# A change to a kernel

A Trainium2 kernel in raw Bass for eight cores. Each change is traced through the code before it is run; then its result is given, and at the end why.

## The inputs

From the reference program:

~~~python
D_MODEL = 1024
BATCH = 1
SEQ = 512
DEPTH = 1
CONV_GROUPS = 8
ATTN_HEADS = 8
HEAD_DIM = D_MODEL // (CONV_GROUPS + ATTN_HEADS)
CONV_WIDTH = CONV_GROUPS * HEAD_DIM
ATTN_WIDTH = ATTN_HEADS * HEAD_DIM
MIX_WIDTH = CONV_WIDTH + ATTN_WIDTH
IN_WIDTH = 3 * CONV_WIDTH + 3 * ATTN_WIDTH
CONV_K = 3
MOBA_BLOCK = 256
MOBA_TOPK = 3
ATTN_Q_CHUNK = 64
PEER_HEADS = 8
PEER_NKEYS = 128
PEER_N_EXPERTS = PEER_NKEYS * PEER_NKEYS
PEER_DKEY = 256
PEER_TOPK = 16
PEER_TOKEN_CHUNK = 128
NORM_EPS = 1e-6
NEG_INF = -1e30
kernel_name = "hybrid_conv_moba_peer_block"
_drawn_inputs = setup_inputs
def setup_inputs(seed: int = 0) -> dict:
    key = jax.random.key(seed)
    ks = jax.random.split(key, 16)
    D = D_MODEL
    def nrm(k, shape, scale):
        return jax.random.normal(k, shape, jnp.float32) * scale
    return {
        "x": nrm(ks[0], (BATCH, SEQ, D), 1.0),
        "c": nrm(ks[1], (BATCH, D), 1.0),
        "ada_w": nrm(ks[2], (DEPTH, D, 6 * D), 0.5 * D ** -0.5),
        "ada_b": nrm(ks[3], (DEPTH, 6 * D), 0.02),
        "mix_pre_gain": 1.0 + nrm(ks[4], (DEPTH, D), 0.02),
        "mix_post_gain": 1.0 + nrm(ks[5], (DEPTH, D), 0.02),
        "w_in": nrm(ks[6], (DEPTH, D, IN_WIDTH), D ** -0.5),
        "conv_w": nrm(ks[7], (DEPTH, CONV_K, CONV_WIDTH), CONV_K ** -0.5),
        "group_gain": 1.0 + nrm(ks[8], (DEPTH, MIX_WIDTH), 0.02),
        "w_out": nrm(ks[9], (DEPTH, MIX_WIDTH, D), MIX_WIDTH ** -0.5),
        "ffn_pre_gain": 1.0 + nrm(ks[10], (DEPTH, D), 0.02),
        "ffn_post_gain": 1.0 + nrm(ks[11], (DEPTH, D), 0.02),
        "peer_wq": nrm(ks[12], (DEPTH, D, PEER_HEADS * PEER_DKEY), D ** -0.5),
        "peer_keys": nrm(ks[13], (DEPTH, PEER_HEADS, 2, PEER_NKEYS, PEER_DKEY // 2), (PEER_DKEY // 2) ** -0.5),
        "peer_u": nrm(ks[14], (DEPTH, PEER_N_EXPERTS, D), D ** -0.5),
        "peer_v": nrm(ks[15], (DEPTH, PEER_N_EXPERTS, D), D ** -0.5),
    }
def setup_inputs(seed=0):
    import zlib
    import numpy as np
    out = dict(_drawn_inputs(seed))
    spreads = {}
    factors = {}
    for name, (base, spread) in spreads.items():
        noise = np.random.default_rng([zlib.crc32(name.encode()), seed]).standard_normal(out[name].shape)
        drawn = base * np.exp(spread * noise) if base else spread * noise
        out[name] = __import__('jax').numpy.asarray(drawn.astype(out[name].dtype))
    for name, factor in factors.items():
        out[name] = (out[name] * factor).astype(out[name].dtype)
    return out
~~~

## The kernel

This version passes the check below. Parts that the changes do not touch are left out, as marked.

~~~python
from contextlib import ExitStack
import numpy as np
import concourse.bass as bass
from concourse import mybir
from concourse.alu_op_type import AluOpType as ALU
ACT = mybir.ActivationFunctionType
F32 = mybir.dt.float32
F16 = mybir.dt.float16
BF16 = mybir.dt.bfloat16
U32 = mybir.dt.uint32
AX = mybir.AxisListType
CORES = 8
P = 128
D = 1024
T = 512
OWN = T // CORES
HALO = 2
KC = D // P
TT = T // P
BANK = 512
HD = 64
HEADS = 8
PAIRS = HEADS // 2
CONV = 512
HALF = D // 2
GROUPS = D // HD
PH = 8
PG = PH // 2
NK = 128
K16 = 16
EPS = 1e-6
NEG = -1e30
LOG_EXP_TABLES = 6
W_SCALE = 256.0
PG1, PG1P, PGG, PG2, PG2P, PB, PC, PL, NPAR = 0, 8, 16, 24, 32, 40, 88, 96, 97
SH1, SC1, GT1, SH2, SC2, GT2 = (8 * j for j in range(6))
SLOT = 2048
STREAM = ([("ada", SC1), ("ada", SH1), ("k", 0), ("v", 0), ("ada", SC1 + 2), ("ada", SH1 + 2),
           ("ada", SC1 + 4), ("ada", SH1 + 4), ("k", 1), ("v", 1), ("ada", SC1 + 6), ("ada", SH1 + 6)]
          + [("gb", 0), ("q", 0), ("gb", 1), ("q", 1)] + [("ada", GT1 + 2 * j) for j in range(4)]
          + [("gc", 0), ("gc", 1), ("hx", 0), ("hx", 1)] + [("ada", SC2 + 2 * j) for j in range(4)]
          + [("wout", j) for j in (0, 2, 1, 3)] + [("ada", SH2 + 2 * j) for j in range(4)]
          + [("wq", j) for j in (0, 4, 1, 5, 2, 6, 3, 7)] + [("ada", GT2 + 2 * j) for j in range(4)])
WIN_COL = {"gb": 0, "gc": 512, "hx": 1024, "q": 1536, "k": 2048, "v": 2560}
SLOT_AT = {s: n for n, s in enumerate(STREAM)}
RING = 12
ADA_SEEN = list(np.cumsum([2 * (kind == "ada") for kind, _ in STREAM]))
W_SEEN = list(np.cumsum([kind != "ada" for kind, _ in STREAM]))
ROWS = PG * 2 * K16
PQ_COLS = (slice(0, 2 * P), slice(2 * P, 4 * P), slice(4 * P, 8 * P))
PQ_HEADS = ((0,), (1,), (2, 3))
GRING = 2 * RING
class Chain:
    def __init__(self, eng, sem):
        self.eng, self.sem, self.n = eng, sem, 0
    def mark(self, ins):
        self.n += 1
        ins.then_inc(self.sem, 1)
        return self.n
    def settle(self, n=None):
        self.eng.wait_ge(self.sem, self.n if n is None else n)
    def link(self, ins):
        self.mark(ins)
        self.settle()
def build(nc, xT, par, conv_row, mask_row, keys, stream, u, v, out):
    with ExitStack() as ctx:
        def sb(name, shape, dt=F32):
            return ctx.enter_context(nc.sbuf_tensor(name, shape, dt))
        def sem(name):
            return ctx.enter_context(nc.semaphore(name))
        psum = ctx.enter_context(nc.psum_tensor("psum", [P, 8 * BANK], F32))
        def bank(b, n=1):
            return psum[:, BANK * b:BANK * (b + n)]
        ring = sb("ring", [P, RING, SLOT])
        hT = sb("hT", [P, KC, T])
        sq = sb("sq", [P, 2, T])
# ... lines 77 to 94 left out
        twins = sb("twins", [P, P])
# ... lines 96 to 102 left out
        conv_u = sb("conv_u", [P, 4, CONV])
# ... lines 104 to 121 left out
        top_v = sb("top_v", [P, 2, K16])
        top_i = sb("top_i", [P, 2, K16], U32)
        top_f = sb("top_f", [P, 2, K16])
        work = sb("work", [P, 2, NK])
        cand, cand2 = conv_w[:, 0, 0:256], conv_w[:, 0, 256:512]
        hot = conv_w[:, 1, 0:256].rearrange("p (h k a) -> p h k a", h=2, a=K16)
        best_v = sb("best_v", [P, PG, K16])
        best_p = sb("best_p", [P, K16], U32)
        rank = sb("rank", [P, 2, K16], U32)
        sel = sb("sel", [P, 2, K16])
        row_idx = sb("row_idx", [P, PG, K16], U32)
        neg_best = sb("neg_best", [P, PG])
        gate = sb("gate", [P, PG, K16])
        gate_sum = sb("gate_sum", [P, PG])
        dots = sb("dots", [P, PG, K16])
        gelu = sb("gelu", [P, PG, K16])
        w_row = sb("w_row", [P, PG, K16])
        w_diag = conv_u[:, :, :].rearrange("p a b -> p (a b)").rearrange("p (r k t) -> p r k t", r=2, k=K16)
        s_x = [sem(f"x_in{j}") for j in range(KC // 2)]
        s_par, s_conv_in, s_mask, s_keys = (sem(n) for n in ("params_in", "conv_taps_in", "mask_in", "keys_in"))
        s_slot = [sem(f"slot_in{j}") for j in range(RING)]
        s_const = sem("consts_ready")
        s_silu = sem("silu_ready")
        s_spread = sem("consts_spread")
        s_siluc = sem("silu_rows_ready")
        s_taps = sem("conv_taps_ready")
        s_own = sem("own_x_ready")
# ... lines 149 to 195 left out
        s_h2T = sem("h2T_ready")
        s_twin = sem("h2_twinned")
        s_qdone = sem("first_peer_q_done")
        s_pq = sem("peer_q_ready")
        s_pqtr = sem("peer_q_transposed")
        s_pqT = sem("peer_qT_ready")
        s_ps = sem("peer_scores_ready")
        s_idx = sem("row_indices_ready")
        s_gate = sem("gate_exp_ready")
        s_gath = [sem(f"row_in{j}") for j in range(GRING)]
        s_dot = sem("dot_ready")
        s_gelu = sem("gelu_ready")
        s_wd = sem("weights_ready")
        s_vacc = sem("v_row_added")
        s_fin = sem("out_ready")
        s_out = sem("out_stored")
        s_dve = sem("dve_chain")
        s_act = sem("act_chain")
        s_pool = sem("pool_chain")
        def landed(eng, kind, j):
            n = SLOT_AT[(kind, j)]
            eng.wait_ge(s_slot[n % RING], 16 * (n // RING + 1))
            return ring[:, n % RING, :]
        def low_part(w):
            return w[:, 0:SLOT // 2].bitcast(F16)
        def row_buffer(n):
            n %= GRING
            return ring[:, n // 2, D * (n % 2):D * (n % 2) + D]
        def row_in(eng, n):
            eng.wait_ge(s_gath[n % GRING], 16 * (n // GRING + 1))
            return row_buffer(n)
        def gather_number(g, which, k):
            return (2 * g + which) * K16 + k
        KEY_BANK, VALUE_BANK, ATT_BANK, PROB_BANK = (4, 5, 6, 7), (0, 1, 2, 3), (0, 1, 2, 3), (0, 1, 2, 3)
        SILU_BANK, TAP_BANK, OWN_BANK = 1, (3, 4, 5), 6
        STAT_BANK, GBQ_BANK, QT_BANK, GC_BANK, HX_BANK, CONV_BANK, PV_BANK = 0, 4, 5, 6, 7, 4, 5
        YT_BANK, MIX_BANK, SUM_BANK, ROW_BANK, H2T_BANK, TWIN_BANK = (6, 7), 4, 5, (0, 1, 2, 3), 6, 0
        PQ_BANK, PQT_BANK, SCORE_BANK, V_BANK, LAST_SUM_BANK = (4, 7, 3), (2, 6, 2), (5, 4, 7, 2), 6, 5
        block = ctx.enter_context(nc.Block())
        @block.sync
        def _(sp):
            for j in range(KC // 2):
                sp.dma_start(hT[:, 2 * j:2 * j + 2, :], xT[:, 2 * j:2 * j + 2, :]).then_inc(s_x[j], 16)
            for n, (kind, j) in enumerate(STREAM):
                if n >= RING:
                    if STREAM[n - RING][0] == "ada":
                        sp.wait_ge(s_ada, int(ADA_SEEN[n - RING]))
                    else:
                        sp.wait_ge(s_wused, int(W_SEEN[n - RING]))
                sp.dma_start(ring[:, n % RING, :], stream[n]).then_inc(s_slot[n % RING], 16)
                if (kind, j) == ("ada", GT1 + 6):
                    sp.dma_start(keys_sb[:, :, :], keys).then_inc(s_keys, 16)
            sp.wait_ge(s_fin, 1)
            sp.dma_start(out[:, 0:HALF // 2], tmp[:, 0:HALF // 2]).then_inc(s_out, 16)
            sp.wait_ge(s_out, 32)
        @block.gpsimd
        def _(pool):
            ch = Chain(pool, s_pool)
            ch.link(pool.memset(ones[:, :], 1.0))
            ch.link(pool.memset(eps_sb[:, :], EPS))
            ch.link(pool.memset(q_blk[:, :, :], 0.0))
            ch.link(pool.memset(ident[:, :], 0.0))
            ch.link(pool.affine_select(out=ident[:, :], in_=ident[:, :], compare_op=ALU.not_equal, fill=1.0,
                                       base=0, pattern=[[-1, P]], channel_multiplier=1))
            for a in range(2):
                ch.link(pool.tensor_tensor(out=twins[:, OWN * a:OWN * a + OWN], in0=ident[:, 0:OWN],
                                           in1=ident[:, OWN:P], op=ALU.add))
            ch.link(pool.tensor_copy(twins_bf[:, :], twins[:, :]))
            pool.iota(iota16[:, :], pattern=[[1, K16]], base=0, channel_multiplier=0,
                      allow_small_or_imprecise_dtypes=True).then_inc(s_const, 1)
            ch.link(pool.memset(ones_bf[:, :], 1.0))
            ch.link(pool.memset(later[:, :], 0.0))
            ch.link(pool.affine_select(out=later[:, :], in_=later[:, :], compare_op=ALU.is_ge, fill=NEG,
                                       base=0, pattern=[[-1, OWN]], channel_multiplier=1))
            pool.tensor_copy(later_bf[:, :], later[:, :]).then_inc(s_later, 1)
            for j in range(KC // 2):
                pool.wait_ge(s_x[j], 16)
            pool.wait_ge(s_rstd, 1)
            pool.wait_ge(s_spread, 3)
            for kc in range(KC):
                if kc == 2:
                    pool.wait_ge(s_vlo, 1)
                pool.tensor_tensor(out=hT[:, kc, :], in0=hT[:, kc, :], in1=rstd[:, :], op=ALU.mult
                                   ).then_inc(s_xr, 1)
            for n in range(ROWS):
                g, which, k = n // (2 * K16), n // K16 % 2, n % K16
                if which == 0 and k % 8 == 0:
                    pool.wait_ge(s_idx, 2 * g + k // 8 + 1)
                if n < GRING:
                    last = len(STREAM) - RING + n // 2
                    if STREAM[last][0] == "ada":
                        pool.wait_ge(s_ada, int(ADA_SEEN[last]))
                    else:
                        pool.wait_ge(s_wused, int(W_SEEN[last]))
                else:
                    m = n - GRING
                    pool.wait_ge(s_vacc if m // K16 % 2 else s_dot, m // (2 * K16) * K16 + m % K16 + 1)
                pool.indirect_dma_start(out=row_buffer(n), out_offset=None, in_=v if which else u,
                                        in_offset=bass.IndirectOffsetOnAxis(ap=row_idx[:, g, k:k + 1], axis=0)
                                        ).then_inc(s_gath[n % GRING], 16)
        @block.scalar
        def _(act):
            ch = Chain(act, s_act)
            tmp_sq = h2[:, :]
            def log_exp_tables():
                act.add_instruction(mybir.InstLoadActFuncSet(
                    name=nc.get_next_instruction_name(), engine=mybir.EngineType.Activation, ins=[], outs=[],
                    act_func_set_id=LOG_EXP_TABLES))
            def inverse_root(dst, src, width):
                ch.link(act.activation(dst, src, ACT.Ln, bias=eps_sb[0:dst.shape[0], :], scale=1.0 / width))
                return act.activation(dst, dst, ACT.Exp, scale=-0.5)
            act.dma_start(par_sb[:, :], par).then_inc(s_par, 16)
            act.dma_start(taps_row.rearrange("p t n -> p (t n)"), conv_row).then_inc(s_conv_in, 16)
            act.dma_start(mask_sb[:, :], mask_row).then_inc(s_mask, 16)
            act.wait_ge(s_par, 16)
            act.activation(silu_col[:, :], par_sb[:, PC:PC + KC], ACT.Silu).then_inc(s_silu, 1)
# ... lines 312 to 328 left out
            def modulate(kc):
                act.wait_ge(s_xr, kc + 1)
                act.wait_ge(s_hmod, kc // 2 + 1)
                if kc >= 2:
                    act.wait_ge(s_hlo, kc - 1)
                    act.wait_ge(s_hown, kc - 1)
                h32 = sq[:, kc % 2, :]
                act.activation(h32, hT[:, kc, :], ACT.Identity, bias=mod[:, SH1 + kc:SH1 + kc + 1],
                               scale=mod[:, SC1 + kc:SC1 + kc + 1]).then_inc(s_h32, 1)
                act.wait_ge(s_h32, kc + 1)
                act.activation(h_hi[:, kc, :], h32, ACT.Copy).then_inc(s_hhi, 1)
                act.activation(h_own[:, kc, :], h32[:, 0:OWN + HALO], ACT.Copy).then_inc(s_hown, 1)
            def weight_high(kind, half):
                act.activation(w_hi[kind][:, half, :], landed(act, kind, half), ACT.Copy, scale=W_SCALE
                               ).then_inc(s_whi, 1)
# ... lines 344 to 356 left out
            for j in range(TT):
                act.activation(kT[:, j, :], bank(KEY_BANK[j]), ACT.Copy, scale=1.0 / W_SCALE).then_inc(s_kT, 1)
            act.wait_ge(s_wused, 4)
            for j in range(TT):
                act.activation(v_tok[:, j, :], bank(VALUE_BANK[j]), ACT.Copy, scale=1.0 / W_SCALE).then_inc(s_v, 1)
            act.wait_ge(s_wused, 8)
            act.activation(gbq_sb[OWN:P, :], bank(GBQ_BANK)[OWN:P, :], ACT.Copy, scale=HD ** -0.5).then_inc(s_gbq, 1)
            act.activation(gbq_sb[0:OWN, :], bank(GBQ_BANK)[0:OWN, :], ACT.Copy).then_inc(s_gbq, 1)
            act.wait_ge(s_qtr, 1)
# ... lines 366 to 368 left out
            for hp in range(PAIRS):
                act.wait_ge(s_nmax, hp + 1)
                act.activation(probs[:, hp, :], bank(ATT_BANK[hp]), ACT.Exp, bias=negmax[:, hp:hp + 1],
                               accum_out=psums[:, hp:hp + 1]).then_inc(s_exp, 1)
            act.wait_ge(s_wused, 10)
            act.activation(gc_sb[0:OWN + HALO, :], bank(GC_BANK)[0:OWN + HALO, :], ACT.Copy).then_inc(s_gc, 1)
# ... lines 375 to 380 left out
            inverse_root(gsum[:, :], gsum[:, :], HD).then_inc(s_grstd, 1)
            def modulation_row(r):
                act.wait_ge(s_row, r + 1)
                act.activation(rows[:, r, :], bank(ROW_BANK[r]), ACT.Copy).then_inc(s_rowev, 1)
            def token_norm(r, src, sum_bank):
                act.activation(tmp_sq, src, ACT.Square, accum_out=norm[:, r:r + 1]).then_inc(s_half, 1)
                act.wait_ge(s_whole, r + 1)
                inverse_root(norm[:, r:r + 1], bank(sum_bank)[:, 0:1], D).then_inc(s_nrstd, 1)
# ... lines 389 to 393 left out
            token_norm(1, x_sb[:, :], SUM_BANK)
            modulation_row(2)
            act.wait_ge(s_h2tr, 1)
            act.activation(h2T[:, :, :, :].rearrange("p j a t -> p (j a t)"), bank(H2T_BANK), ACT.Copy
                           ).then_inc(s_h2T, 1)
            for j, cols in enumerate(PQ_COLS):
                n = cols.stop - cols.start
                if j == 0:
                    act.wait_ge(s_qdone, 1)
                else:
                    act.wait_ge(s_wused, 16 + 4 * j)
                act.activation(pq[:, cols], bank(PQ_BANK[j])[:, 0:n], ACT.Copy).then_inc(s_pq, 1)
                act.wait_ge(s_pqtr, j + 1)
                act.activation(pqT[:, cols], bank(PQT_BANK[j])[:, 0:n], ACT.Copy).then_inc(s_pqT, 1)
            for g in range(PG):
                act.wait_ge(s_idx, 2 * g + 2)
                act.activation(gate[:, g, :], best_v[:, g, :], ACT.Exp, bias=neg_best[:, g:g + 1],
                               accum_out=gate_sum[:, g:g + 1]).then_inc(s_gate, 1)
                if g == 0:
                    modulation_row(3)
                act.wait_ge(s_dot, (g + 1) * K16)
                act.activation(gelu[:, g, :], dots[:, g, :], ACT.Gelu_apprx_tanh).then_inc(s_gelu, 1)
            log_exp_tables()
            act.wait_ge(s_vacc, PG * K16)
            token_norm(2, bank(V_BANK), LAST_SUM_BANK)
            act.wait_ge(s_fin, 2)
            act.dma_start(out[:, HALF // 2:HALF], tmp[:, HALF // 2:HALF]).then_inc(s_out, 16)
        @block.vector
        def _(dve):
            ch = Chain(dve, s_dve)
            def ada_slot(first, silu=silu_c[:, :]):
                w = landed(dve, "ada", first)
                for j in range(2):
                    col = first + j
                    dve.tensor_tensor_reduce(out=w[:, D * j:D * j + D], in0=w[:, D * j:D * j + D],
                                             in1=silu, scale=1.0, scalar=0.0, op0=ALU.mult, op1=ALU.add,
                                             accum_out=mod[:, col:col + 1]).then_inc(s_ada, 1)
            def add_bias(col, n=8):
                dve.wait_ge(s_ada, int(ADA_SEEN[SLOT_AT[("ada", col + n - 2)]]))
                return dve.tensor_tensor(mod[:, col:col + n], mod[:, col:col + n], par_sb[:, PB + col:PB + col + n],
                                         ALU.add)
            def scale_of(col, gain, n=8):
                return dve.scalar_tensor_tensor(out=mod[:, col:col + n], in0=mod[:, col:col + n], scalar=1.0,
                                                in1=par_sb[:, gain:gain + n], op0=ALU.add, op1=ALU.mult)
            def gate_of(col, gain):
                return dve.tensor_tensor(mod[:, col:col + 8], mod[:, col:col + 8], par_sb[:, gain:gain + 8], ALU.mult)
# ... lines 440 to 446 left out
            def low_of_h(kc):
                dve.wait_ge(s_hhi, kc + 1)
                dve.tensor_tensor(h_lo[:, kc, :], sq[:, kc % 2, :], h_hi[:, kc, :], ALU.subtract).then_inc(s_hlo, 1)
            def weight_low(kind, half, done):
                w = landed(dve, kind, half)
                dve.wait_ge(s_whi, 2 * half + (1 if kind == "k" else 2))
                dve.scalar_tensor_tensor(out=low_part(w), in0=w, scalar=W_SCALE, in1=w_hi[kind][:, half, :],
                                         op0=ALU.mult, op1=ALU.subtract).then_inc(done, 1)
            dve.wait_ge(s_par, 16)
            dve.wait_ge(s_spread, 1)
# ... lines 457 to 505 left out
            def transposed(a):
                dve.wait_ge(s_ytr, a + 1)
                half = slice(KC // 2 * a, KC // 2 * a + KC // 2)
                dve.tensor_tensor(yT[:, half, :], bank(YT_BANK[a])[:, 0:PAIRS * OWN].rearrange("p (k t) -> p k t", t=OWN),
                                  par_sb[:, PGG:PGG + KC][:, half].unsqueeze(2).to_broadcast([P, KC // 2, OWN]),
                                  ALU.mult).then_inc(s_yT, 1)
            dve.wait_ge(s_conv, 1)
            dve.wait_ge(s_gbq, 2)
# ... lines 514 to 531 left out
            dve.scalar_tensor_tensor(out=x_sb[:, :], in0=tmp[:, :], scalar=norm[:, 0:1], in1=x_sb[:, :],
                                     op0=ALU.mult, op1=ALU.add).then_inc(s_x1, 1)
            ada_slot(SH2 + 6)
            add_bias(SH2).then_inc(s_mod, 1)
# ... lines 536 to 540 left out
            dve.scalar_tensor_tensor(out=h2[:, :], in0=tmp[:, :], scalar=norm[:, 1:2], in1=rows[:, 2, :],
                                     op0=ALU.mult, op1=ALU.add).then_inc(s_h2, 1)
            def top8(units, r):
                part = slice(8 * r, 8 * r + 8)
                def step(put, seen=None):
                    marks = []
                    for n, (vals, idx, src, left) in enumerate(units):
                        if seen is not None:
                            ch.settle(seen[n])
                        marks.append(ch.mark(put(vals, idx, left if r else src, src, left)))
                    return marks
# ... lines 552 to 557 left out
                ch.settle()
            def choose(g):
                dve.wait_ge(s_ps, g + 1)
                src = bank(SCORE_BANK[g])[:, 0:2 * NK]
                for r in range(2):
                    top8([(top_v[:, p, :], top_i[:, p, :], src[:, NK * p:NK * p + NK], work[:, p, :])
                          for p in range(2)], r)
                dve.tensor_copy(top_f[:, :, :], top_i[:, :, :])
                ch.link(dve.tensor_tensor(cand.rearrange("p (a b) -> p a b", a=K16),
                                          top_v[:, 0, :].unsqueeze(2).to_broadcast([P, K16, K16]),
                                          top_v[:, 1, :].unsqueeze(1).to_broadcast([P, K16, K16]), ALU.add))
                for r in range(2):
                    part = slice(8 * r, 8 * r + 8)
                    top8([(best_v[:, g, :], best_p[:, :], cand, cand2)], r)
                    if r == 0:
                        dve.tensor_scalar(neg_best[:, g:g + 1], best_v[:, g, 0:1], -1.0, None, ALU.mult)
                    dve.tensor_scalar(rank[:, 0, part], best_p[:, part], 4, None, ALU.logical_shift_right)
                    ch.link(dve.tensor_scalar(rank[:, 1, part], best_p[:, part], 15, None, ALU.bitwise_and))
                    ch.link(dve.tensor_tensor(hot, rank[:, :, part].unsqueeze(3).to_broadcast([P, 2, 8, K16]),
                                              iota16[:, :].unsqueeze(1).unsqueeze(1).to_broadcast([P, 2, 8, K16]),
                                              ALU.is_equal))
                    ch.link(dve.tensor_tensor(hot, hot, top_f[:, :, :].unsqueeze(2).to_broadcast([P, 2, 8, K16]),
                                              ALU.mult))
                    ch.link(dve.tensor_reduce(sel[:, :, part], hot, AX.X, ALU.add))
                    dve.scalar_tensor_tensor(out=row_idx[:, g, part], in0=sel[:, 0, part], scalar=float(NK),
                                             in1=sel[:, 1, part], op0=ALU.mult, op1=ALU.add).then_inc(s_idx, 1)
            def multiply(g):
                dve.wait_ge(s_twin, 2)
                for k in range(K16):
                    w = row_in(dve, gather_number(g, 0, k))
                    dve.tensor_tensor_reduce(out=w, in0=w, in1=bank(TWIN_BANK, 2), scale=1.0, scalar=0.0, op0=ALU.mult,
                                             op1=ALU.add, accum_out=dots[:, g, k:k + 1]).then_inc(s_dot, 1)
                dve.wait_ge(s_gate, g + 1)
                ch.link(dve.reciprocal(gate_sum[:, g:g + 1], gate_sum[:, g:g + 1]))
                dve.wait_ge(s_gelu, g + 1)
                ch.link(dve.scalar_tensor_tensor(out=w_row[:, g, :], in0=gelu[:, g, :], scalar=gate_sum[:, g:g + 1],
                                                 in1=gate[:, g, :], op0=ALU.mult, op1=ALU.mult))
                if g >= 2:
                    dve.wait_ge(s_vacc, (g - 1) * K16)
                dve.tensor_tensor(w_diag[:, g % 2, :, :], twins[:, 0:OWN].unsqueeze(1).to_broadcast([P, K16, OWN]),
                                  w_row[:, g, :].unsqueeze(2).to_broadcast([P, K16, OWN]), ALU.mult
                                  ).then_inc(s_wd, 1)
            choose(0)
            for j in range(4):
                ada_slot(GT2 + 2 * j)
            ch.link(add_bias(GT2))
            gate_of(GT2, PG2P).then_inc(s_mod, 1)
            choose(1)
            multiply(0)
            choose(2)
            multiply(1)
            choose(3)
            multiply(2)
            multiply(3)
            dve.wait_ge(s_rowev, 4)
            dve.wait_ge(s_half, 3)
            ch.link(dve.tensor_tensor(tmp[:, :], bank(V_BANK), rows[:, 3, :], ALU.mult))
            dve.wait_ge(s_nrstd, 3)
            for a in range(2):
                part = slice(HALF // 2 * a, HALF // 2 * a + HALF // 2)
                dve.scalar_tensor_tensor(out=tmp[:, part], in0=tmp[:, part], scalar=norm[:, 2:3], in1=x_sb[:, part],
                                         op0=ALU.mult, op1=ALU.add).then_inc(s_fin, 1)
        @block.tensor
        def _(pe):
            def project(kind, dst, lhs, kcs=range(KC)):
                for kc in kcs:
                    half, k = kc // 4, kc % 4
                    w = landed(pe, kind, half)
                    ins = pe.matmul(dst, lhs(kc), w[:, BANK * k:BANK * k + BANK], start=(kc == 0), stop=(kc == KC - 1))
                    if k == 3:
                        ins.then_inc(s_wused, 1)
            def project_half(first, second, half, dst, lhs, ks=range(4)):
                w = [landed(pe, kind, j) for kind, j in (first, second)]
                for k in ks:
                    kc = 4 * half + k
                    for a in range(2):
                        ins = pe.matmul(dst[OWN * a:OWN * a + OWN, :], lhs(kc), w[a][:, BANK * k:BANK * k + BANK],
                                        start=(kc == 0), stop=(kc == KC - 1))
                        if k == 3:
                            ins.then_inc(s_wused, 1)
            def spread_row(r, col):
                for j in range(KC // 2):
                    for a in range(2):
                        c = col + KC // 2 * a + j
                        ins = pe.matmul(bank(ROW_BANK[r])[OWN * a:OWN * a + OWN, P * j:P * j + P],
                                        mod[:, c:c + 1].to_broadcast([P, OWN]), ident[:, :], start=True, stop=True)
                ins.then_inc(s_row, 1)
            def add_halves(r, sum_bank):
                pe.wait_ge(s_half, r + 1)
                pe.matmul(bank(sum_bank)[:, 0:1], twins[:, :], norm[:, r:r + 1], start=True, stop=True
                          ).then_inc(s_whole, 1)
# ... lines 649 to 677 left out
                def keys_part(w, h, start=False, stop=False):
                    for j in range(TT):
                        ins = pe.matmul(bank(KEY_BANK[j]), w[:, BANK * k + P * j:BANK * k + P * j + P], h[:, kc, :],
                                        start=start, stop=stop)
                    return ins
                def values_part(h, w, start=False, stop=False):
                    for j in range(TT):
                        ins = pe.matmul(bank(VALUE_BANK[j]), h[:, kc, P * j:P * j + P],
                                        w[:, BANK * k:BANK * k + BANK], start=start, stop=stop)
                    return ins
# ... lines 688 to 706 left out
            def gc(kcs):
                project("gc", bank(GC_BANK)[0:OWN + HALO, :], lambda kc: h_own[:, kc, :], kcs)
# ... lines 709 to 736 left out
            def transpose_heads(a):
                part = slice(OWN * a, OWN * a + OWN)
                for j in range(KC // 2):
                    ins = pe.transpose(bank(YT_BANK[a])[:, OWN * j:OWN * j + OWN], y[part, P * j:P * j + P],
                                       ident[part, part])
                ins.then_inc(s_ytr, 1)
            def mix(half):
                pe.wait_ge(s_yT, half + 1)
                project_half(("wout", half), ("wout", 2 + half), half, bank(MIX_BANK), lambda kc: yT[:, kc, :])
# ... lines 746 to 769 left out
            def twin_rows(a):
                part = slice(OWN * a, OWN * a + OWN)
                pe.matmul(bank(TWIN_BANK + a), twins[part, :], h2[part, :], start=True, stop=True).then_inc(s_twin, 1)
            def expert_queries(part):
                cols = PQ_COLS[part]
                n, pair, at = cols.stop - cols.start, cols.start // BANK, cols.start % BANK
# ... lines 776 to 783 left out
                if at + n < BANK:
                    ins.then_inc(s_qdone, 1)
            def transpose_queries(part):
                cols = PQ_COLS[part]
                pe.wait_ge(s_pq, part + 1)
                for at in range(cols.start, cols.stop, P):
                    ins = pe.transpose(bank(PQT_BANK[part])[:, at - cols.start:at - cols.start + P], pq[:, at:at + P],
                                       ident[:, :])
                ins.then_inc(s_pqtr, 1)
            def expert_scores(part):
                pe.wait_ge(s_pqT, part + 1)
                for g in PQ_HEADS[part]:
                    for p in range(2):
                        for hh in range(2):
                            at = P * (2 * g + p) + OWN * hh
                            ins = pe.matmul(bank(SCORE_BANK[g])[OWN * hh:OWN * hh + OWN, NK * p:NK * p + NK],
                                            pqT[:, at:at + OWN], keys_sb[:, 2 * (PG * hh + g) + p, :],
                                            start=True, stop=True)
                    ins.then_inc(s_ps, 1)
# ... lines 803 to 809 left out
            expert_scores(0)
            expert_queries(1)
            transpose_queries(1)
            expert_scores(1)
            expert_queries(2)
            transpose_queries(2)
            expert_scores(2)
            pe.wait_ge(s_mod, 4)
            spread_row(3, GT2)
            for g in range(PG):
                pe.wait_ge(s_wd, g + 1)
                for k in range(K16):
                    w = row_in(pe, gather_number(g, 1, k))
                    for a in range(2):
                        ins = pe.matmul(bank(V_BANK)[OWN * a:OWN * a + OWN, :], w_diag[:, g % 2, k, :],
                                        w[:, BANK * a:BANK * a + BANK], start=(g == 0 and k == 0),
                                        stop=(g == PG - 1 and k == K16 - 1))
                    ins.then_inc(s_vacc, 1)
            add_halves(2, LAST_SUM_BANK)
def slots(w, cols):
    w = w[:, cols:cols + 512].reshape(2, 4, P, 512)
    return w.transpose(0, 2, 1, 3).reshape(2, P, SLOT)
def columns(vec):
    return vec.reshape(-1, P).T
def kernel(**inputs):
    import concourse.bacc as bacc
    from concourse.bass_utils import run_bass_kernel_spmd as run
    i = {k: np.asarray(a) for k, a in inputs.items()}
    ada = i["ada_w"][0].T.reshape(48, P, D)
    stream = np.empty((len(STREAM), P, SLOT), np.float32)
    for n, (kind, j) in enumerate(STREAM):
        if kind == "ada":
            stream[n] = ada[j:j + 2].transpose(1, 0, 2).reshape(P, SLOT)
        else:
            w, col = ((i["w_out"][0], 512 * (j // 2)) if kind == "wout" else
                      (i["peer_wq"][0], 512 * (j // 2)) if kind == "wq" else (i["w_in"][0], WIN_COL[kind]))
            stream[n] = slots(w, col)[j % 2]
    x = i["x"][0]
    par = np.concatenate([columns(i[n][0]) for n in (
        "mix_pre_gain", "mix_post_gain", "group_gain", "ffn_pre_gain", "ffn_post_gain", "ada_b")]
        + [columns(i["c"])], axis=1)
    shared = {
        "conv_row": np.ascontiguousarray(i["conv_w"][0].reshape(1, 3 * CONV)),
        "keys": np.ascontiguousarray(i["peer_keys"][0].reshape(2 * PH, NK, P).transpose(2, 0, 1)),
        "stream": stream,
        "u": np.ascontiguousarray(i["peer_u"][0]),
        "v": np.ascontiguousarray(i["peer_v"][0]),
    }
    maps = []
    for core in range(CORES):
        order = (OWN * core - HALO + np.arange(T)) % T
        own = OWN * core + np.arange(OWN)
        mask_row = np.where(order > own[-1], NEG, 0.0).astype(np.float32).reshape(1, T)
        there = np.ones((P, 1), np.float32)
        there[0:HALO, 0] = order[0:HALO] < OWN * core
        maps.append({
            "xT": np.ascontiguousarray(x[order].T.reshape(KC, P, T).transpose(1, 0, 2)),
            "par": np.concatenate([par, there], axis=1),
            "conv_row": shared["conv_row"],
            "mask_row": mask_row,
            **{n: shared[n] for n in ("keys", "stream", "u", "v")},
        })
    nc = bacc.Bacc("TRN2", target_bir_lowering=False, num_devices=1)
    args = [nc.dram_tensor(name, a.shape, mybir.dt.from_np(a.dtype), kind="ExternalInput").ap()
            for name, a in maps[0].items()]
    out = nc.dram_tensor("out", (P, HALF), F32, kind="ExternalOutput").ap()
    build(nc, *args, out)
    r = run(nc, maps, core_ids=list(range(CORES)))
    halves = np.stack([r.results[core]["out"] for core in range(CORES)]).reshape(CORES, 2, OWN, HALF)
    return np.ascontiguousarray(halves.transpose(0, 2, 1, 3)).reshape(1, T, D)
~~~

## The check

Each version is built for the chip and then run in the instruction-level simulator with its race detector on. The run must end, and the outputs must be finite and agree with the reference within bounds. A version can fail by a data race, a semaphore race, a deadlock, NaN or inf, wrong values, a read of memory that it has not written, or a refusal by the build. The simulator fills memory that was never written with NaN and refuses most reads of bytes that still belong to an earlier tile.

## Change 1, to the kernel above

~~~diff
--- before.py
+++ after.py
@@ -46,10 +46,12 @@
 RING = 12
 ADA_SEEN = list(np.cumsum([2 * (kind == "ada") for kind, _ in STREAM]))
 W_SEEN = list(np.cumsum([kind != "ada" for kind, _ in STREAM]))
-ROWS = PG * 2 * K16
+BLOCKS = PG * K16
+BATCH = 4
+BATCHES = BLOCKS // BATCH
+SPLIT = BLOCKS - BATCH
 PQ_COLS = (slice(0, 2 * P), slice(2 * P, 4 * P), slice(4 * P, 8 * P))
 PQ_HEADS = ((0,), (1,), (2, 3))
-GRING = 2 * RING
 class Chain:
     def __init__(self, eng, sem):
         self.eng, self.sem, self.n = eng, sem, 0
@@ -62,7 +64,7 @@
     def link(self, ins):
         self.mark(ins)
         self.settle()
-def build(nc, xT, par, conv_row, mask_row, keys, stream, u, v, out):
+def build(nc, xT, par, conv_row, mask_row, keys, stream, uv, out):
     with ExitStack() as ctx:
         def sb(name, shape, dt=F32):
             return ctx.enter_context(nc.sbuf_tensor(name, shape, dt))
@@ -136,7 +138,10 @@
         dots = sb("dots", [P, PG, K16])
         gelu = sb("gelu", [P, PG, K16])
         w_row = sb("w_row", [P, PG, K16])
-        w_diag = conv_u[:, :, :].rearrange("p a b -> p (a b)").rearrange("p (r k t) -> p r k t", r=2, k=K16)
+        w_diag = conv_u[:, 0, :].rearrange("p (r k t) -> p r k t", r=2, k=BATCH)
+        half_f = sb("half_f", [P, BATCH])
+        half_idx = sb("half_idx", [P, 2, BATCH], U32)
+        uv_half = uv.rearrange("e (r d) -> (e r) d", r=2)
         s_x = [sem(f"x_in{j}") for j in range(KC // 2)]
         s_par, s_conv_in, s_mask, s_keys = (sem(n) for n in ("params_in", "conv_taps_in", "mask_in", "keys_in"))
         s_slot = [sem(f"slot_in{j}") for j in range(RING)]
@@ -202,7 +207,9 @@
         s_ps = sem("peer_scores_ready")
         s_idx = sem("row_indices_ready")
         s_gate = sem("gate_exp_ready")
-        s_gath = [sem(f"row_in{j}") for j in range(GRING)]
+        s_gath = [sem(f"block_in{j}") for j in range(RING)]
+        s_vrow = [sem(f"last_v_in{j}") for j in range(BATCH)]
+        s_hidx = sem("half_row_indices_ready")
         s_dot = sem("dot_ready")
         s_gelu = sem("gelu_ready")
         s_wd = sem("weights_ready")
@@ -218,21 +225,24 @@
             return ring[:, n % RING, :]
         def low_part(w):
             return w[:, 0:SLOT // 2].bitcast(F16)
-        def row_buffer(n):
-            n %= GRING
-            return ring[:, n // 2, D * (n % 2):D * (n % 2) + D]
-        def row_in(eng, n):
-            eng.wait_ge(s_gath[n % GRING], 16 * (n // GRING + 1))
-            return row_buffer(n)
-        def gather_number(g, which, k):
-            return (2 * g + which) * K16 + k
+        def block(n):
+            return ring[:, n % RING, :]
+        def u_rows(eng, n):
+            eng.wait_ge(s_gath[n % RING], 16 * (n // RING + 1))
+            return block(n)[:, 0:D]
+        def v_rows(eng, n):
+            if n >= SPLIT:
+                eng.wait_ge(s_vrow[n - SPLIT], 16)
+            else:
+                eng.wait_ge(s_gath[n % RING], 16 * (n // RING + 1))
+            return block(n)[:, D:2 * D]
         KEY_BANK, VALUE_BANK, ATT_BANK, PROB_BANK = (4, 5, 6, 7), (0, 1, 2, 3), (0, 1, 2, 3), (0, 1, 2, 3)
         SILU_BANK, TAP_BANK, OWN_BANK = 1, (3, 4, 5), 6
         STAT_BANK, GBQ_BANK, QT_BANK, GC_BANK, HX_BANK, CONV_BANK, PV_BANK = 0, 4, 5, 6, 7, 4, 5
         YT_BANK, MIX_BANK, SUM_BANK, ROW_BANK, H2T_BANK, TWIN_BANK = (6, 7), 4, 5, (0, 1, 2, 3), 6, 0
         PQ_BANK, PQT_BANK, SCORE_BANK, V_BANK, LAST_SUM_BANK = (4, 7, 3), (2, 6, 2), (5, 4, 7, 2), 6, 5
-        block = ctx.enter_context(nc.Block())
-        @block.sync
+        program = ctx.enter_context(nc.Block())
+        @program.sync
         def _(sp):
             for j in range(KC // 2):
                 sp.dma_start(hT[:, 2 * j:2 * j + 2, :], xT[:, 2 * j:2 * j + 2, :]).then_inc(s_x[j], 16)
@@ -248,7 +258,7 @@
             sp.wait_ge(s_fin, 1)
             sp.dma_start(out[:, 0:HALF // 2], tmp[:, 0:HALF // 2]).then_inc(s_out, 16)
             sp.wait_ge(s_out, 32)
-        @block.gpsimd
+        @program.gpsimd
         def _(pool):
             ch = Chain(pool, s_pool)
             ch.link(pool.memset(ones[:, :], 1.0))
@@ -277,23 +287,35 @@
                     pool.wait_ge(s_vlo, 1)
                 pool.tensor_tensor(out=hT[:, kc, :], in0=hT[:, kc, :], in1=rstd[:, :], op=ALU.mult
                                    ).then_inc(s_xr, 1)
-            for n in range(ROWS):
-                g, which, k = n // (2 * K16), n // K16 % 2, n % K16
-                if which == 0 and k % 8 == 0:
+            for n in range(BLOCKS):
+                g, k = n // K16, n % K16
+                if k % 8 == 0:
                     pool.wait_ge(s_idx, 2 * g + k // 8 + 1)
-                if n < GRING:
-                    last = len(STREAM) - RING + n // 2
+                if n < RING:
+                    last = len(STREAM) - RING + n
                     if STREAM[last][0] == "ada":
                         pool.wait_ge(s_ada, int(ADA_SEEN[last]))
                     else:
                         pool.wait_ge(s_wused, int(W_SEEN[last]))
                 else:
-                    m = n - GRING
-                    pool.wait_ge(s_vacc if m // K16 % 2 else s_dot, m // (2 * K16) * K16 + m % K16 + 1)
-                pool.indirect_dma_start(out=row_buffer(n), out_offset=None, in_=v if which else u,
-                                        in_offset=bass.IndirectOffsetOnAxis(ap=row_idx[:, g, k:k + 1], axis=0)
-                                        ).then_inc(s_gath[n % GRING], 16)
-        @block.scalar
+                    pool.wait_ge(s_vacc, n - RING + 1)
+                if n < SPLIT:
+                    pool.indirect_dma_start(out=block(n), out_offset=None, in_=uv,
+                                            in_offset=bass.IndirectOffsetOnAxis(ap=row_idx[:, g, k:k + 1], axis=0)
+                                            ).then_inc(s_gath[n % RING], 16)
+                else:
+                    if n == SPLIT:
+                        pool.wait_ge(s_hidx, 1)
+                    pool.indirect_dma_start(
+                        out=block(n)[:, 0:D], out_offset=None, in_=uv_half,
+                        in_offset=bass.IndirectOffsetOnAxis(ap=half_idx[:, 0, n - SPLIT:n - SPLIT + 1], axis=0)
+                    ).then_inc(s_gath[n % RING], 16)
+            for j in range(BATCH):
+                pool.indirect_dma_start(
+                    out=block(SPLIT + j)[:, D:2 * D], out_offset=None, in_=uv_half,
+                    in_offset=bass.IndirectOffsetOnAxis(ap=half_idx[:, 1, j:j + 1], axis=0)
+                ).then_inc(s_vrow[j], 16)
+        @program.scalar
         def _(act):
             ch = Chain(act, s_act)
             tmp_sq = h2[:, :]
@@ -405,20 +427,26 @@
                 act.activation(pq[:, cols], bank(PQ_BANK[j])[:, 0:n], ACT.Copy).then_inc(s_pq, 1)
                 act.wait_ge(s_pqtr, j + 1)
                 act.activation(pqT[:, cols], bank(PQT_BANK[j])[:, 0:n], ACT.Copy).then_inc(s_pqT, 1)
-            for g in range(PG):
+            def gate_exp(g):
                 act.wait_ge(s_idx, 2 * g + 2)
                 act.activation(gate[:, g, :], best_v[:, g, :], ACT.Exp, bias=neg_best[:, g:g + 1],
                                accum_out=gate_sum[:, g:g + 1]).then_inc(s_gate, 1)
-                if g == 0:
-                    modulation_row(3)
-                act.wait_ge(s_dot, (g + 1) * K16)
-                act.activation(gelu[:, g, :], dots[:, g, :], ACT.Gelu_apprx_tanh).then_inc(s_gelu, 1)
+            gate_exp(0)
+            modulation_row(3)
+            gate_exp(1)
+            for b in range(BATCHES):
+                g, k = b * BATCH // K16, b * BATCH % K16
+                if k == 0 and 1 <= g < PG - 1:
+                    gate_exp(g + 1)
+                act.wait_ge(s_dot, (b + 1) * BATCH)
+                act.activation(gelu[:, g, k:k + BATCH], dots[:, g, k:k + BATCH], ACT.Gelu_apprx_tanh
+                               ).then_inc(s_gelu, 1)
             log_exp_tables()
-            act.wait_ge(s_vacc, PG * K16)
+            act.wait_ge(s_vacc, BLOCKS)
             token_norm(2, bank(V_BANK), LAST_SUM_BANK)
             act.wait_ge(s_fin, 2)
             act.dma_start(out[:, HALF // 2:HALF], tmp[:, HALF // 2:HALF]).then_inc(s_out, 16)
-        @block.vector
+        @program.vector
         def _(dve):
             ch = Chain(dve, s_dve)
             def ada_slot(first, silu=silu_c[:, :]):
@@ -581,34 +609,51 @@
                     ch.link(dve.tensor_reduce(sel[:, :, part], hot, AX.X, ALU.add))
                     dve.scalar_tensor_tensor(out=row_idx[:, g, part], in0=sel[:, 0, part], scalar=float(NK),
                                              in1=sel[:, 1, part], op0=ALU.mult, op1=ALU.add).then_inc(s_idx, 1)
-            def multiply(g):
-                dve.wait_ge(s_twin, 2)
-                for k in range(K16):
-                    w = row_in(dve, gather_number(g, 0, k))
-                    dve.tensor_tensor_reduce(out=w, in0=w, in1=bank(TWIN_BANK, 2), scale=1.0, scalar=0.0, op0=ALU.mult,
-                                             op1=ALU.add, accum_out=dots[:, g, k:k + 1]).then_inc(s_dot, 1)
+            def split_last_rows():
+                dve.wait_ge(s_idx, 2 * PG)
+                ch.link(dve.tensor_copy(half_f[:, :], row_idx[:, PG - 1, K16 - BATCH:K16]))
+                dve.tensor_scalar(half_idx[:, 0, :], half_f[:, :], 2.0, None, ALU.mult)
+                dve.tensor_scalar(half_idx[:, 1, :], half_f[:, :], 2.0, 1.0, ALU.mult, ALU.add).then_inc(s_hidx, 1)
+            def gates(g):
                 dve.wait_ge(s_gate, g + 1)
                 ch.link(dve.reciprocal(gate_sum[:, g:g + 1], gate_sum[:, g:g + 1]))
-                dve.wait_ge(s_gelu, g + 1)
-                ch.link(dve.scalar_tensor_tensor(out=w_row[:, g, :], in0=gelu[:, g, :], scalar=gate_sum[:, g:g + 1],
-                                                 in1=gate[:, g, :], op0=ALU.mult, op1=ALU.mult))
-                if g >= 2:
-                    dve.wait_ge(s_vacc, (g - 1) * K16)
-                dve.tensor_tensor(w_diag[:, g % 2, :, :], twins[:, 0:OWN].unsqueeze(1).to_broadcast([P, K16, OWN]),
-                                  w_row[:, g, :].unsqueeze(2).to_broadcast([P, K16, OWN]), ALU.mult
+                ch.link(dve.tensor_scalar(gate[:, g, :], gate[:, g, :], gate_sum[:, g:g + 1], None, ALU.mult))
+            def dot_batch(b):
+                dve.wait_ge(s_twin, 2)
+                for n in range(BATCH * b, BATCH * b + BATCH):
+                    w = u_rows(dve, n)
+                    dve.tensor_tensor_reduce(out=w, in0=w, in1=bank(TWIN_BANK, 2), scale=1.0, scalar=0.0, op0=ALU.mult,
+                                             op1=ALU.add, accum_out=dots[:, n // K16, n % K16:n % K16 + 1]
+                                             ).then_inc(s_dot, 1)
+            def weigh_batch(b):
+                g, k = b * BATCH // K16, b * BATCH % K16
+                part = slice(k, k + BATCH)
+                dve.wait_ge(s_gelu, b + 1)
+                ch.link(dve.tensor_tensor(w_row[:, g, part], gelu[:, g, part], gate[:, g, part], ALU.mult))
+                if b >= 2:
+                    dve.wait_ge(s_vacc, (b - 1) * BATCH)
+                dve.tensor_tensor(w_diag[:, b % 2, :, :], twins[:, 0:OWN].unsqueeze(1).to_broadcast([P, BATCH, OWN]),
+                                  w_row[:, g, part].unsqueeze(2).to_broadcast([P, BATCH, OWN]), ALU.mult
                                   ).then_inc(s_wd, 1)
             choose(0)
             for j in range(4):
                 ada_slot(GT2 + 2 * j)
             ch.link(add_bias(GT2))
             gate_of(GT2, PG2P).then_inc(s_mod, 1)
-            choose(1)
-            multiply(0)
-            choose(2)
-            multiply(1)
-            choose(3)
-            multiply(2)
-            multiply(3)
+            gates(0)
+            for b in range(BATCHES):
+                if b * BATCH % K16 == 0:
+                    g = b * BATCH // K16
+                    if g + 1 < PG:
+                        choose(g + 1)
+                    if g + 1 == PG - 1:
+                        split_last_rows()
+                    if g:
+                        gates(g)
+                dot_batch(b)
+                if b:
+                    weigh_batch(b - 1)
+            weigh_batch(BATCHES - 1)
             dve.wait_ge(s_rowev, 4)
             dve.wait_ge(s_half, 3)
             ch.link(dve.tensor_tensor(tmp[:, :], bank(V_BANK), rows[:, 3, :], ALU.mult))
@@ -617,7 +662,7 @@
                 part = slice(HALF // 2 * a, HALF // 2 * a + HALF // 2)
                 dve.scalar_tensor_tensor(out=tmp[:, part], in0=tmp[:, part], scalar=norm[:, 2:3], in1=x_sb[:, part],
                                          op0=ALU.mult, op1=ALU.add).then_inc(s_fin, 1)
-        @block.tensor
+        @program.tensor
         def _(pe):
             def project(kind, dst, lhs, kcs=range(KC)):
                 for kc in kcs:
@@ -816,15 +861,14 @@
             expert_scores(2)
             pe.wait_ge(s_mod, 4)
             spread_row(3, GT2)
-            for g in range(PG):
-                pe.wait_ge(s_wd, g + 1)
-                for k in range(K16):
-                    w = row_in(pe, gather_number(g, 1, k))
-                    for a in range(2):
-                        ins = pe.matmul(bank(V_BANK)[OWN * a:OWN * a + OWN, :], w_diag[:, g % 2, k, :],
-                                        w[:, BANK * a:BANK * a + BANK], start=(g == 0 and k == 0),
-                                        stop=(g == PG - 1 and k == K16 - 1))
-                    ins.then_inc(s_vacc, 1)
+            for n in range(BLOCKS):
+                if n % BATCH == 0:
+                    pe.wait_ge(s_wd, n // BATCH + 1)
+                w = v_rows(pe, n)
+                for a in range(2):
+                    ins = pe.matmul(bank(V_BANK)[OWN * a:OWN * a + OWN, :], w_diag[:, n // BATCH % 2, n % BATCH, :],
+                                    w[:, BANK * a:BANK * a + BANK], start=(n == 0), stop=(n == BLOCKS - 1))
+                ins.then_inc(s_vacc, 1)
             add_halves(2, LAST_SUM_BANK)
 def slots(w, cols):
     w = w[:, cols:cols + 512].reshape(2, 4, P, 512)
@@ -852,8 +896,7 @@
         "conv_row": np.ascontiguousarray(i["conv_w"][0].reshape(1, 3 * CONV)),
         "keys": np.ascontiguousarray(i["peer_keys"][0].reshape(2 * PH, NK, P).transpose(2, 0, 1)),
         "stream": stream,
-        "u": np.ascontiguousarray(i["peer_u"][0]),
-        "v": np.ascontiguousarray(i["peer_v"][0]),
+        "uv": np.concatenate([i["peer_u"][0], i["peer_v"][0]], axis=1),
     }
     maps = []
     for core in range(CORES):
@@ -867,7 +910,7 @@
             "par": np.concatenate([par, there], axis=1),
             "conv_row": shared["conv_row"],
             "mask_row": mask_row,
-            **{n: shared[n] for n in ("keys", "stream", "u", "v")},
+            **{n: shared[n] for n in ("keys", "stream", "uv")},
         })
     nc = bacc.Bacc("TRN2", target_bir_lowering=False, num_devices=1)
     args = [nc.dram_tensor(name, a.shape, mybir.dt.from_np(a.dtype), kind="ExternalInput").ap()
~~~

### Trace

1. Hunks in order.
- Constants: `ROWS` and `GRING` go; `BLOCKS` = 64, `BATCH` = 4, `BATCHES` = 16, `SPLIT` = 60 come.
- `build` takes `uv` instead of `u, v`.
- `w_diag` shrinks to `conv_u[:, 0, :]`; `half_f`, `half_idx` and the view `uv_half` are new.
- `s_gath` has 12 members; `s_vrow` (4) and `s_hidx` are new.
- `block(n)`, `u_rows` and `v_rows` replace the row helpers; the Block object becomes `program`.
- Pool gathers 60 whole blocks, then 4 u halves, then 4 v halves.
- Scalar: `gate_exp`, and gelu by batches of 4.
- Vector: `split_last_rows`, `gates`, `dot_batch`, `weigh_batch`.
- Tensor: one loop over 64 blocks, banks unchanged.
- Host: `uv` concatenated.

2. Names and operands. `block` is now a function, and all five decorators read `@program.`, so nothing calls `block.sync`. The dictionary order is xT, par, conv_row, mask_row, keys, stream, uv, which matches `build(nc, xT, par, conv_row, mask_row, keys, stream, uv, out)`. `uv` is [16384, 2048]; splitting a row as (r d) with r=2 gives strides 2048 and 1024, so (e r) merges into a single stride of 1024 over 32768 rows. Row 2e is u's row e and row 2e+1 is v's row e, matching the concatenation on axis 1.

3. Space. `half_f` is 16 bytes and `half_idx` 32 bytes per partition. Growth is tiny, and the semaphores fall from 24 to 12+4+1. `w_diag`: 2·4·64 = 512 = `CONV`, so the split fits.

4. Are the first twelve blocks written into free slots? `STREAM` has 12+4+4+4+4+4+4+8+4 = 48 entries. For n = 0, `last` = 36, ring slot 0; n = 11 gives 47, slot 11. `block(n)` is slot n, so each gather waits for its own slot's last user. Slots 36 to 43 are wq (`s_wused`), and 44 to 47 are ada GT2 (`s_ada`, up to `ADA_SEEN[47]` = 48). The wait matches the slot overwritten.

5. Later reuse. n = 12 waits `s_vacc` >= 1, that is block 0's v matmul. Has Vector also finished its in-place write of block 0's u half by then? `dot_batch(0)` precedes `weigh_batch(0)`, which waits `s_gelu` 1, itself behind `s_dot` 4; then `s_wd` 1 lets Tensor run, and only then `s_vacc` 1. The chain covers both halves. Middle, n = 30: waits `s_vacc` 19, block 18, slot 6; right. Last, n = 63: waits 52, block 51, slot 3.

6. Gather semaphores. Slot 0 takes n = 0, 12, 24, 36, 48, 60; block 60 waits 16·6 = 96 in `u_rows`. Two in flight on one semaphore is the case the Trainium skill's page "DMA: Bandwidth & Descriptors" warns about, where early increments of a later DMA fill the count. Here gather n+12 is issued only after `s_vacc` n+1, which lies behind Vector's and Tensor's waits on gather n. No two overlap.

7. The split blocks. Gathers 60 to 63 write `block(n)[:, 0:D]`; the v halves write `[:, D:2 * D]` of the same slots 0 to 3, and Tensor reads them behind `s_vrow[n - SPLIT]` >= 16, one increment of 16 each. Are the old v bytes, blocks 48 to 51, finished? Pool has already waited `s_vacc` 49 to 52 in its loop. The u and v halves touch disjoint columns, so Vector's in-place product may overlap with the v transfer harmlessly.

8. `half_idx`. `split_last_rows` runs when g+1 = 3, at b = 8, right after `choose(3)`; `s_idx` is then headed for 8 and the wait for `2 * PG` = 8 is met by Vector's own earlier instructions. The copy reads columns 12 to 15 of group 3, which are blocks 60 to 63. It is linked before the two scalings. The largest value is 2·16383+1 = 32767, exact in fp32 and in range. Only the second scaling raises `s_hidx`: does the first finish earlier? The Trainium skill's tensor page describes Vector's queue as strict FIFO, and its vector page has the next op start only when the pipe empties, so the later completion covers it. `choose` likewise publishes `neg_best` through a later `s_idx`. The f32-to-U32 output has the same form as `row_idx`.

9. `w_diag` reuse. `weigh_batch(b)` for b >= 2 waits `s_vacc` >= 4(b-1). b = 2 writes half 0 after batch 0 (4 matmul pairs); b = 15 waits 56, so batches 0 to 13 are done, including 13, the last user of half 1. Tensor indexes `n // BATCH % 2, n % BATCH` and waits `s_wd` >= n//4+1; block 63 waits 16, and 16 increments exist.

10. Gates. `gates(g)` takes the reciprocal, links, then scales `gate` in place and links, before any `weigh_batch` of that group. At b = 4, `weigh_batch(3)` still uses group 0, already scaled by the call before the loop. Each group is scaled once: 0 before the loop, then 1, 2, 3 at b = 4, 8, 12. Gelu times gate over sum is the earlier product regrouped.

11. Can the engines wait in a circle? Vector at `gates(0)` needs `s_gate` 1, from Scalar after its pq loop, which needs Tensor's parts 1 and 2. Their banks are 7, 6, 3, 2 and scores 4, 7, 2; bank 5, which `choose(0)` reads, is not rewritten. The body of `expert_queries` is partly left out, but no printed bank demands `choose(1)`. Scalar then does `modulation_row(3)`, fed by `s_mod` 4, already issued by Vector.
`gate_exp(1)` needs `s_idx` 4: `choose(1)` precedes `dot_batch(0)`. At b = 4, `gate_exp(2)` needs 6, and `choose(2)` precedes `dot_batch(4)`; Vector's `gates(1)` there needs only `s_gate` 2, issued earlier. At b = 8, `gate_exp(3)` needs 8, and `gates(2)` needs 3, given at b = 4. At b = 12, `gates(3)` needs 4, given at b = 8.

12. Ring depth. `dot_batch(b)` needs block 4b+3, whose gather waits `s_vacc` 4b-8, that is batches 0 to b-3. Vector has by then run `weigh_batch(b-2)`. At b = 15: block 63 needs 52, batches 0 to 12, with `weigh_batch(13)` done. v halves come after all u halves, so batch 15's dots do not wait on them. No circle.

13. PSUM. V sums start only at n = 0 for both 64-partition halves, in separate quadrants, and continue with flags off to n = 63. Scalar's last read of bank 6 raises `s_pqT`, which Tensor awaits. `token_norm(2)` waits `s_vacc` 64. Vector's dot operand still has one PSUM input.

14. Weighing. No fault followed from any step. The riskiest new access is the overwrite of a block whose u half Vector modifies, gated on `s_vacc` alone; `dve.wait_ge(s_gelu, b + 1)` before `s_wd` closes it. What remains is the builder's treatment of an 8 KiB gathered row, about which the Trainium skill states no limit that these gathers cross. The forecast is a pass.

Verdict before the run: it passes the check (chance of passing: 88 in 100).

### Result

The version passed the check. It also gave the right result on a Trainium2 chip.

## Why change 1 passed

A near version failed with a data race:

~~~text
RaceCondition: Single-core race (core 0)
READ(row_idx) without proper synchronization with prior op WRITE(row_idx) which is DVE instruction #363, but this READ is only synchronized with DVE instructions through #362.
Prior Instruction I-1252 : DVE TensorScalarPtr wait:S[dve_chain]>=123 out=[dt.uint32@row_idx_set+56:[[64, 128], [1, 8]]] in=[dt.float32@sel_set+8:[[32, 128], [1, 8]], 128, dt.float32@sel_set+24:[[32, 128], [1, 8]]] op0=AluOpType.mult reverse0=False op1=AluOpType.add reverse1=False apply_transpose=False is_tensor_scalar_addr=False is_scalar_tensor_tensor=True is_tensor_tensor_scan=False negate_second_output=False  update:S[row_indices_ready]++1
[cut]
~~~

From that version to this one:

~~~diff
--- before.py
+++ after.py
@@ -611,4 +611,5 @@
                                              in1=sel[:, 1, part], op0=ALU.mult, op1=ALU.add).then_inc(s_idx, 1)
             def split_last_rows():
+                dve.wait_ge(s_idx, 2 * PG)
                 ch.link(dve.tensor_copy(half_f[:, :], row_idx[:, PG - 1, K16 - BATCH:K16]))
                 dve.tensor_scalar(half_idx[:, 0, :], half_f[:, :], 2.0, None, ALU.mult)
~~~

The easiest place to break is the read in `split_last_rows`: `tensor_copy(half_f[:, :], row_idx[:, PG - 1, K16 - BATCH:K16])`. It comes right after `choose(3)`, whose last instruction writes `row_idx[:, g, part]` and raises only `s_idx`. The `s_dve` chain stops at the linked `tensor_reduce` before it, so no chain wait covers that write.

The line that keeps it right is `dve.wait_ge(s_idx, 2 * PG)`. Four groups with two increments each give 8, and the eighth increment belongs to that last write.

The near version lacked only this line. Its message names a READ and a WRITE of `row_idx` but prints only the writing instruction; the reader is in the part that is cut, and the copy is the only printed Vector read of `row_idx`. The write, DVE #363, starts at `row_idx_set+56` for 8 elements; with 16 per group that is group 3, columns 8 to 15. It raises `row_indices_ready`. The READ was synchronized only through #362, likely that `tensor_reduce`. The copy reads columns 12 to 15, inside the write.

The rule is in the message. The Trainium skill's VectorE page supports it for the chip: its DRAIN does not make a same-engine read-after-write safe, and stale reads were measured. The near version on a chip: not run. The passing version also gave the right result there.

The trace in hindsight. Step 8 decided it: it found the wait for `2 * PG` and counted 8, the columns and the blocks correctly. But it passed over why the wait is needed, and step 14 named the `s_vacc` overwrite as riskiest instead.

Step 8 is also false where it says the vector page "has the next op start only when the pipe empties": the same page adds that a next op which is not held starts earlier, and that DRAIN is no data-visibility fence. That reasoning, applied to the copy, would have excused the near version's race. The two `half_idx` writes sharing `s_hidx` drew no complaint from the simulator.

Step 11 rested partly on the left-out body of `expert_queries`; the completed run settles that no circle forms.

To carry over. When a change adds a Vector read of a buffer that Vector itself just wrote, check that the semaphore increment of the writer or of a later Vector compute instruction is waited for, or that an explicit drain stands between: here `s_idx`, since the `s_dve` chain ended one instruction earlier.
